# A change to a kernel

A Trainium2 kernel in raw Bass. Each change is traced through the code before it is run; then its result is given, and at the end why.

## The inputs

From the reference program:

~~~python
D_MODEL = 1024
BATCH = 1
SEQ = 256
DEPTH = 2
N_A = DEPTH // 2
N_B = DEPTH - N_A
N_META = 16
A_EXPAND = 128
A_HEADS = D_MODEL // A_EXPAND
A_DV = D_MODEL // A_HEADS
A_CHUNK = 64
B_HEADS = 16
B_HDIM = D_MODEL // B_HEADS
Q_BLOCK = 128
FG_BIAS_INIT = 2.0
D_FF = ((8 * D_MODEL // 3 + 63) // 64) * 64
CONV_W = 3
EPS = 1e-6
N_MIXERS = 2
N_GDN_LAYERS = (DEPTH + N_MIXERS - 1) // N_MIXERS
N_MLA_LAYERS = DEPTH // N_MIXERS
GDN_HEADS = 8
GDN_HEAD_DIM = 128
GDN_KEY_DIM = GDN_HEADS * GDN_HEAD_DIM
GDN_VALUE_DIM = GDN_HEADS * GDN_HEAD_DIM
GDN_CONV = 4
GDN_CHUNK = 64
GDN_IN = 2 * GDN_KEY_DIM + 2 * GDN_VALUE_DIM + 2 * GDN_HEADS
MLA_HEADS = 8
MLA_NOPE = 128
MLA_ROPE = 64
MLA_V = 128
MLA_Q_RANK = 384
MLA_KV_RANK = 256
MLA_IN = MLA_Q_RANK + MLA_KV_RANK + MLA_ROPE
ROPE_THETA = 10000.0
D_FF_2 = ((8 * D_MODEL + 3 * 256 - 1) // (3 * 256)) * 256
N_MOD = 6
_drawn_inputs = setup_inputs
def setup_inputs(seed=0):
    out = dict(first_inputs(seed))
    for name, value in second_inputs(seed + 1).items():
        if name != "x":
            out[name + "_2"] = value
    return out
def setup_inputs(seed=0):
    import zlib
    import numpy as np
    out = dict(_drawn_inputs(seed))
    spreads = {}
    factors = {'ada_b_2': 4.253,
     'norm_mix_g_2': 7.288,
     'norm_ffn_g_2': 5.751,
     'gdn_norm_g_2': 8.0,
     'mla_q_norm_g_2': 8.0,
     'mla_kv_norm_g_2': 8.0,
     'mla_w_uq_2': 2.704}
    for name, (base, spread) in spreads.items():
        noise = np.random.default_rng([zlib.crc32(name.encode()), seed]).standard_normal(out[name].shape)
        drawn = base * np.exp(spread * noise) if base else spread * noise
        out[name] = __import__('jax').numpy.asarray(drawn.astype(out[name].dtype))
    for name, factor in factors.items():
        out[name] = (out[name] * factor).astype(out[name].dtype)
    return out
~~~

## The kernel

This version passes the check below. Parts that the changes do not touch are left out, as marked.

~~~python
from contextlib import ExitStack
import concourse.bass as bass
from concourse import mybir
F32 = mybir.dt.float32
F32R = mybir.dt.float32r
ALU = mybir.AluOpType
ACT = mybir.ActivationFunctionType
AX = mybir.AxisListType
P = 128
D = 1024
KD = D // P
META = 16
SEQ = 256
T1 = META + SEQ
HEADS = 8
FOX_HEADS = 16
FF_TILES = 22
HALF_FF = FF_TILES // 2
CONV_LEAD = 2
EPS = 1e-6
NEG = -1e30
SLOTS = 4
LEAD = 3
ITEM = 16 * P
# ... lines 25 to 64 left out
    def __init__(self, ctx, nc, name):
        self.sem = ctx.enter_context(nc.semaphore(name))
        self.base = 0
    def at(self, n):
        return self.base + n
    def passed(self, n):
        self.base += n
def fused_model(nc, w, params_d, consts_d, hT_d, c_d, pos_d, out_d):
    with ExitStack() as ctx:
        def sbuf(c, name, shape, dt=F32):
            return c.enter_context(nc.sbuf_tensor(name, shape, dt))
# ... lines 76 to 78 left out
        rstd = sbuf(ctx, "rstd", [P, T1])
        std = sbuf(ctx, "std", [P, T1])
        work = sbuf(ctx, "work", [P, KD, T1])
# ... lines 82 to 86 left out
        w_hi = sbuf(ctx, "w_hi", [P, SLOTS, ITEM], F32R)
        w_lo = sbuf(ctx, "w_lo", [P, SLOTS, ITEM], F32R)
        bank = [ctx.enter_context(nc.psum_tensor(f"bank{i}", [P, 512], F32)) for i in range(8)]
        sigs = {}
        def sig(name):
            if name not in sigs:
                sigs[name] = Signal(ctx, nc, name)
            return sigs[name]
        def par(name, i=0, n=1, p0=0, p1=P):
            if isinstance(i, int):
                return params[p0:p1, PCOL[name] + i:PCOL[name] + i + n]
            return params[p0:p1, bass.ds(i + PCOL[name], n)]
        def con(name, c0=0, n=None, p0=0, p1=P):
            n = dict(CONSTS)[name] - c0 if n is None else n
            return consts[p0:p1, CCOL[name] + c0:CCOL[name] + c0 + n]
        ident, ones = con("ident"), con("ones")
        raw_loaded = [ctx.enter_context(nc.semaphore(f"raw_loaded{s}")) for s in range(SLOTS)]
        hi_split = sig("hi_split")
        lo_split = sig("lo_split")
        item_done = sig("item_done")
        item_out = sig("item_out")
        starts, at = {}, 0
# ... lines 109 to 143 left out
        def mod_column(dve, room, a, s, turn):
# ... lines 145 to 155 left out
            dve.tensor_tensor(d, mod_sum[:, s, :], par("ada_b", at, 2), ALU.add).then_inc(mod_made.sem, 1)
        def split_hi(act, r, s, turn, blocks):
            act.wait_ge(raw_loaded[s], (turn + 1) * 16)
            if not isinstance(r, int) or r >= SLOTS:
                act.wait_ge(item_done.sem, r - (SLOTS - 1))
            act.activation(w_hi[:, s, 0:blocks * P], raw[:, s, 0:blocks * P], ACT.Copy).then_inc(hi_split.sem, 1)
        def split_lo(dve, r, s, turn, blocks):
            dve.wait_ge(hi_split.sem, r + 1)
            dve.tensor_tensor(w_lo[:, s, 0:blocks * P], raw[:, s, 0:blocks * P],
                              w_hi[:, s, 0:blocks * P].bitcast(F32), ALU.subtract).then_inc(lo_split.sem, 1)
# ... lines 166 to 172 left out
            cut = max(first, first + n - LEAD)
            each(eng, first, cut, step, head)
            for r in range(cut, first + n):
                step(r, r % SLOTS, r // SLOTS)
        class Product:
# ... lines 178 to 189 stand in the diff
                def hosting(r, s):
                    if limited:
                        return isinstance(r, int) and r - first < hosts * every and (r - first) % every == min(1, every - 1)
                    return (s - first) % SLOTS % every == min(1, every - 1)
                ahead = LEAD + SLOTS
# ... lines 195 to 198 left out
                if sums:
                    act_out = branch_out(name, tiles, sums, squares, halves)
                if resid:
                    act_out, dve_out, dve_late, pool_out = resid.act_out, resid.dve_out, resid.dve_late, resid.pool_out
# ... lines 203 to 213 left out
                def sync(sp):
# ... lines 215 to 226 left out
                    if hosts and room_free:
                        sp.wait_ge(item_done.sem, room_free)
                    if hosts and room_ready:
                        sp.wait_ge(room_ready[0].sem, room_ready[0].at(room_ready[1]))
                    if hosts and mod_first:
                        sp.wait_ge(mod_used.sem, mod_first)
                    for i in range(min(places, hosts)):
                        mod_load(sp, room, mod_first + i, i)
                    cut = max(first, first + n - ahead)
                    each(sp, first, cut, step, head)
                    for r in range(cut, first + n):
# ... lines 238 to 244 stand in the diff
                            split_ahead(act, split_hi, r, s, turn, first + n, blocks)
                        if root and isinstance(r, int) and r == first:
                            root.act_root(act)
                        if act_out:
                            act_out(act, r - first, (s - first) % SLOTS, lambda t: where(r, s, t))
# ... lines 250 to 255 left out
                    if work_free:
                        act.wait_ge(mod_used.sem, work_free)
                    if sqrt_next:
                        act.activation(std[:, 0:1], eps_col[:, 0:1], ACT.Sqrt)
                    if resid:
                        resid.act_first(act, first)
# ... lines 262 to 268 stand in the diff
                            split_ahead(dve, split_lo, r, s, turn, first + n, blocks)
                        if root and isinstance(r, int) and r == first:
                            root.dve_root(dve)
                        if dve_out:
                            dve_out(dve, r - first, (s - first) % SLOTS, lambda t: where(r, s, t))
# ... lines 274 to 292 left out
                def tensor(pe):
                    def both_tiles(r, s):
                        for k in range(k_tiles):
                            pe.wait_ge(x_ready.sem, x_ready.at(x_step * (k // x_pair + 1) + x_off))
                            for t in range(tiles):
                                o = where(r, s, t)[:, 0:width]
                                b = slice((t * k_tiles + k) * P, (t * k_tiles + k + 1) * P)
                                pe.matmul(o, w_hi[:, s, b], x_hi[:, k, cols[0]:cols[1]], start=k == 0, stop=False)
                                pe.matmul(o, w_hi[:, s, b], x_lo[:, k, cols[0]:cols[1]], start=False, stop=False)
# ... lines 302 to 311 stand in the diff
                            pe.wait_ge(item_out.sem, i - 1)
                        elif (s - first) % 2 == 0:
                            pe.wait_ge(item_out.sem, i - 2)
                        k0 = HALF_FF * ((s - first) % 2) if halves else 0
                        both = root and isinstance(r, int) and r == first
# ... lines 317 to 319 left out
                        for t in range(0 if both else tiles):
                            o = where(r, s, t)[:, 0:width]
                            for k in range(opened if isinstance(r, int) and r <= first + 1 else 0, k_tiles):
# ... lines 323 to 326 left out
                                if entry and isinstance(r, int) and r == first and t == 0:
                                    pe.wait_ge(entry.split.sem, entry.split.at(k + 1))
# ... lines 329 to 370 left out
                def passed():
                    if sums:
                        branch_squared.passed(KD)
                        branch_summed.passed(KD)
                    if entry:
                        entry.passed()
                    if resid:
                        resid.passed()
                    for name_, count in signals:
                        sig(name_).passed(count)
                self.sync, self.scalar, self.vector, self.gpsimd, self.tensor = sync, scalar, vector, gpsimd, tensor
                self.passed = passed
        one_room = work[:, :, :].rearrange("p k t -> p (k t)")[:, 0:2 * D].rearrange("p (s t k) -> p s t k", s=1, t=2)
# ... lines 384 to 435 left out
        def item_ready(eng, name, j):
            eng.wait_ge(item_done.sem, j + (starts[name][0] + 1))
# ... lines 438 to 467 left out
                def dve_out(dve, j, s, where):
                    if halves and s % 2 == 0:
                        return
                    item_ready(dve, name, j)
                    for t, at, _ in places(j, s):
                        d = row(h, at, META, T1)
                        dve.scalar_tensor_tensor(d, where(t)[:, 0:SEQ], col(gate, at), d, ALU.mult,
                                                 ALU.add).then_inc(added.sem, 1)
                    dve.wait_ge(added.sem, added.at((j + 1) // 2 if halves else (j + 1) * tiles))
                    dve.sem_inc(item_out.sem, 2 if halves else 1)
# ... lines 478 to 506 left out
                def pe_root(pe):
                    pe.wait_ge(gathered.sem, gathered.at(KD))
                    pe.matmul(bank[7][:, 0:SEQ], ones, total, start=True, stop=True).then_inc(summed.sem, 1)
                def act_root(act):
                    act.wait_ge(summed.sem, summed.at(1))
                    act.activation(std[:, 0:SEQ], bank[7][:, 0:SEQ], ACT.Sqrt, scale=1.0 / D,
                                   bias=eps_col[:, 0:1]).then_inc(rooted.sem, 1)
# ... lines 514 to 521 left out
            def passed(self):
                for s_, n_ in self.counts:
                    s_.passed(n_)
        class NormEntry:
            def __init__(self, src, n, cols, gain, x_hi, x_lo, shift=None, residual=None, stats=True, count=D,
# ... lines 527 to 567 left out
                def dve(dve):
                    roots = [0]
                    def invert():
                        roots[0] += 1
                        dve.wait_ge(std_made.sem, std_made.at(roots[0]))
                        dve.reciprocal(rstd[:, c0:c1], std[:, c0:c1]).then_inc(rstd_made.sem, 1)
                        dve.wait_ge(rstd_made.sem, rstd_made.at(roots[0]))
                    def add(k):
                        dve.wait_ge(weighed.sem, weighed.at(k + 1))
                        dve.tensor_tensor(h[:, k, c0:c1], h[:, k, c0:c1], work[:, k, c0:c1],
                                          ALU.add).then_inc(h_added.sem, 1)
                    def low(k):
                        dve.wait_ge(x_high.sem, x_high.at(k + 1))
                        x = work[:, k, c0:c1] if gain else src(k)
                        hi = x_hi[:, k, x_cols].bitcast(F32)
                        if shift:
                            ins = dve.scalar_tensor_tensor(x_lo[:, k, x_cols], x, shift(k), hi, ALU.add, ALU.subtract)
                        else:
                            ins = dve.tensor_tensor(x_lo[:, k, x_cols], x, hi, ALU.subtract)
                        ins.then_inc(x_split.sem, 1)
# ... lines 588 to 601 left out
                    if stats:
                        if residual:
                            dve.wait_ge(h_added.sem, h_added.at(n))
# ... lines 605 to 615 left out
                def pe(pe):
                    if stats:
                        for k in range(n):
                            pe.wait_ge(squared.sem, squared.at(k + 1))
                            last = pe.matmul(bank[6][:, 0:c1 - c0], ones, work[:, k, c0:c1], start=k == 0,
                                             stop=k == n - 1)
                        last.then_inc(summed.sem, 1)
                self.act, self.dve, self.pe = act, dve, pe
# ... lines 624 to 629 stand in the diff
                         "x_split")
                squared, summed, logged, ready, gated, normed, high, x_split = map(sig, names)
                self.split = x_split
                self.counts = [(s_, n) for s_ in (squared, summed, logged, ready, gated, normed, high, x_split)]
                def act(act):
                    def high_part(k):
                        act.wait_ge(normed.sem, normed.at(k + 1))
                        act.activation(x_hi[:, k, 0:width], work[:, k, 0:width], ACT.Copy).then_inc(high.sem, 1)
                    for k in range(n):
                        act.activation(head_sq[:, k, :], o[:, k, :], ACT.Square).then_inc(squared.sem, 1)
                    for k in range(n):
                        act.wait_ge(summed.sem, summed.at(k + 1))
                        act.activation(head_sq[:, k, :], bank[k][:, 0:width], ACT.Ln, scale=1.0 / P,
                                       bias=eps_col[:, 0:1]).then_inc(logged.sem, 1)
                    for k in range(n):
                        act.wait_ge(logged.sem, logged.at(k + 1))
                        act.activation(head_sq[:, k, :], head_sq[:, k, :], ACT.Exp, scale=-0.5).then_inc(ready.sem, 1)
# ... lines 647 to 650 left out
                def pool(pool):
                    for k in range(n):
                        pool.tensor_tensor(work[:, k, 0:width], o[:, k, :], gate(k), ALU.mult).then_inc(gated.sem, 1)
# ... lines 654 to 658 left out
                def dve(dve):
                    def low(k):
                        dve.wait_ge(high.sem, high.at(k + 1))
                        dve.tensor_tensor(x_lo[:, k, 0:width], work[:, k, 0:width], x_hi[:, k, 0:width].bitcast(F32),
                                          ALU.subtract).then_inc(x_split.sem, 1)
                    def norm(k):
                        dve.wait_ge(ready.sem, ready.at(k + 1))
                        dve.wait_ge(gated.sem, gated.at(k + 1))
                        dve.scalar_tensor_tensor(work[:, k, 0:width], work[:, k, 0:width], gain(k), head_sq[:, k, :],
                                                 ALU.mult, ALU.mult).then_inc(normed.sem, 1)
                    for k in range(n):
                        norm(k)
                        if k >= 2:
                            low(k - 2)
                    low(n - 2)
                    low(n - 1)
                self.act, self.dve, self.pe, self.pool = act, dve, pe, pool
            def passed(self):
                for s_, n_ in self.counts:
                    s_.passed(n_)
        eps_col = sbuf(ctx, "eps_col", [P, 1])
# ... lines 680 to 700 left out
        def modulation_scales(parts):
            with nc.Block() as block:
                @block.vector
                def _(dve):
                    for layer, part, gains in parts:
# ... lines 706 to 779 stand in the diff
            act_s = sbuf(phase, f"act_{name}", [P, 2, SEQ])
            prod = sbuf(phase, f"prod_{name}", [P, 2, SEQ])
            z_made, silued, multiplied, high, halved = (sig(x) for x in ("z_made", "silued", "multiplied", "a_high",
                                                                         "a_split"))
            def dve_out(dve, j, s, where):
                item_ready(dve, name, j)
                if not isinstance(j, int) or j >= 2:
                    dve.wait_ge(silued.sem, silued.at(j - 1))
                    dve.wait_ge(multiplied.sem, multiplied.at(j - 1))
                for t in range(2):
                    dve.tensor_tensor(z[:, 2 * (s % 2) + t, :], where(t)[:, 0:SEQ + 2], rstd[:, 0:SEQ + 2],
                                      ALU.mult).then_inc(z_made.sem, 1)
                dve.wait_ge(z_made.sem, z_made.at(j * 2 + 2))
                dve.sem_inc(item_out.sem, 1)
            def act_out(act, j, s, where):
                act.wait_ge(z_made.sem, z_made.at(j * 2 + 1))
                if not isinstance(j, int) or j >= 2:
                    act.wait_ge(multiplied.sem, multiplied.at(j - 1))
                act.activation(act_s[:, s % 2, :], z[:, 2 * (s % 2), 0:SEQ], ACT.Silu,
                               bias=z[:, 2 * (s % 2), SEQ:SEQ + 1]).then_inc(silued.sem, 1)
            def dve_late(dve, j, s, where):
                dve.wait_ge(silued.sem, silued.at(j + 1))
                if not isinstance(j, int) or j >= 2:
                    dve.wait_ge(halved.sem, halved.at(j - 1))
                up = z[:, 2 * (s % 2) + 1, :]
                dve.scalar_tensor_tensor(prod[:, s % 2, :], up[:, 0:SEQ], up[:, SEQ:SEQ + 1], act_s[:, s % 2, :], ALU.add,
                                         ALU.mult).then_inc(multiplied.sem, 1)
            def pool_out(pool, j, s):
                pool.wait_ge(multiplied.sem, multiplied.at(j + 1))
                hi = a_hi[:, j, :] if isinstance(j, int) else a_hi[:, bass.ds(j, 1), :]
                lo = a_lo[:, j, :] if isinstance(j, int) else a_lo[:, bass.ds(j, 1), :]
                pool.tensor_copy(hi, prod[:, s % 2, :]).then_inc(high.sem, 1)
                pool.wait_ge(high.sem, high.at(j + 1))
                pool.tensor_tensor(lo, prod[:, s % 2, :], hi.bitcast(F32), ALU.subtract).then_inc(halved.sem, 1)
            return Product(name, 2, KD, x_hi, x_lo, (0, SEQ + 2), act_out=act_out, dve_out=dve_out, dve_late=dve_late,
                           pool_out=pool_out, root=root, x_ready=root.split, x_off=1, room=one_room,
                           room_free=room_free,
                           signals=(("z_made", 2 * n), ("silued", n), ("multiplied", n), ("a_high", n), ("a_split", n)))
# ... lines 818 to 824 stand in the diff
            return Product(down, 1, HALF_FF, a_hi, a_lo, (0, SEQ), halves=True, sqrt_next=True, squares=squares, room=room,
                           room_free=starts[down][0], room_ready=(sig("a_split"), FF_TILES), x_ready=sig("a_split"),
                           resid=resid)
        class Hgrn:
            def __init__(self, scope, x_hi, x_lo, q, f, v, g):
                k = work
                tiles = [(0, META), (META, P), (META + P, P)]
# ... lines 832 to 844 left out
                f_made, k_made, logged, summed = sig("f_made"), sig("k_made"), sig("f_logged"), sig("b_summed")
# ... lines 846 to 849 left out
                silued, cleared = sig("gates_silued"), sig("pool_cleared")
# ... lines 851 to 1037 left out
                def scalar(act):
# ... lines 1039 to 1094 left out
                    act.sem_inc(item_out.sem, len(A_ITEMS))
# ... lines 1096 to 1099 left out
                def passed():
                    entry.passed()
                    for s_, n_ in ((lb_max, 3), (cleared, 1), (lb_exp, 1), (lb_done, 4), (half_done, len(turn) // 2),
                                   (copied_out, len(turn)), (f_made, HEADS), (k_made, HEADS), (logged, HEADS),
                                   (summed, HEADS), (exped, 2 * HEADS), (q_in, HEADS), (k_in_made, HEADS),
                                   (diffed, 2 * HEADS), (diff_exped, HEADS), (k_out_made, HEADS), (kept, HEADS),
                                   (turned, HEADS), (copied, HEADS), (masked, HEADS), (ds_done, HEADS),
                                   (stated, n_chunks * HEADS), (o_done, HEADS), (o_out, HEADS), (silued, 1)):
                        s_.passed(n_)
                self.sync, self.scalar, self.vector, self.gpsimd, self.tensor = sync, scalar, vector, gpsimd, tensor
                self.passed = passed
        with ExitStack() as outer:
            qfig = sbuf(outer, "qfig", [P, 4 * KD, T1])
            q, f, v, g = (qfig[:, i * KD:(i + 1) * KD, :] for i in range(4))
            with ExitStack() as phase:
                x_hi, x_lo = sbuf(phase, "x_hi_a", [P, KD, T1], F32R), sbuf(phase, "x_lo_a", [P, KD, T1], F32R)
                run(Hgrn(phase, x_hi, x_lo, q, f, v, g))
            with ExitStack() as phase:
# ... lines 1118 to 1125 stand in the diff
                a_lo = sbuf(phase, f"a_lo_{up}", [P, FF_TILES, width], F32R)
# ... lines 1127 to 1138 stand in the diff
                nt, n_heads, dv = len(chunks), FOX_HEADS, P // 2
                offs = [sum(q0 + qn for q0, qn in chunks[:x]) for x in range(nt)]
                cols = offs[-1] + T1
                pt_off = {1: 0, 2: T1 - META}
                pt_cols = T1 - META + P
# ... lines 1144 to 1156 left out
                high = sbuf(scope, "fox_high", [P, 2, T1], F32R)
                o_part = sbuf(scope, "fox_o_part", [P, 2, T1])
                x_hi, x_lo = sbuf(inner, "x_hi_c", [P, KD, T1], F32R), sbuf(inner, "x_lo_c", [P, KD, T1], F32R)
                low = sbuf(inner, "fox_low", [P, 2, T1], F32R)
                keys_hi = sbuf(inner, "fox_keys_hi", [P, 3, 2, T1], F32R)
                keys_lo = sbuf(inner, "fox_keys_lo", [P, 3, 2, T1], F32R)
                entry = NormEntry(lambda k: h[:, k, :], KD, (0, T1), gain1(1, 0), x_hi, x_lo,
                                  residual=(gain1(0, 3), True))
# ... lines 1165 to 1195 left out
                closing[tile("gate", 0)] = starts["fox_gate"][0]
                opening = {tile(x, 2 * g): starts[f"fox_{x}{g}"][0] for x in "qkv" for g in range(4)}
                opening[tile("gate", 0)] = starts["fox_gate"][0]
# ... lines 1199 to 1243 left out
                            if event == tile("gate", 0):
# ... lines 1245 to 1462 left out
                            tile_taken(act, tile("gate", 0))
# ... lines 1464 to 1509 left out
                def passed():
                    entry.passed()
                    for s_, n_ in ((half_done, len(halves)), (copied_out, len(copies)), (made_high, 2 * KD),
                                   (made_low, 2 * KD), (stacked, 12 * KD), (kv_made, KD), (x_read, KD - 1), (kv_high, KD),
                                   (kv_split, KD), (a_step, 3), (c_step, 4), (mask_made, 4), (ones_set, 1), (scored, n_heads),
                                   (maxed, nt * n_heads), (exped, nt * n_heads), (scaled, nt * n_heads),
                                   (added, nt * n_heads), (inverted, nt * n_heads), (p_turned, n_heads),
                                   (pt_copied, n_heads), (pv_done, n_heads), (o_out, n_heads // 2),
                                   (o_split, n_heads)):
                        s_.passed(n_)
                self.sync, self.scalar, self.vector, self.gpsimd, self.tensor = sync, scalar, vector, gpsimd, tensor
                self.passed = passed
        class Gdn:
            def __init__(self, scope, qkvg, both, entry, x_hi, x_lo):
# ... lines 1524 to 1541 left out
                G, B, R, BR = 0, 32, 64, 96
# ... lines 1543 to 1575 left out
                def at(pos, kind, *args):
                    plan.append((round(pos, 3), len(plan), kind, args))
# ... lines 1578 to 1745 left out
                        pe.wait_ge(t_new.sem, t_new.at(nth["update", (u, l)] + 1))
# ... lines 1747 to 1769 left out
                        pe.wait_ge(t_new.sem, t_new.at(nth["update", (u, levels - 1)] + 1))
# ... lines 1771 to 1854 left out
                            dve.tensor_tensor_scan(rows[G:G + H, c], con("ones", p1=H), room(3, 0, H)[:, c], 0.0, ALU.mult,
                                                   ALU.add).then_inc(d_step.sem, 1)
# ... lines 1857 to 2103 left out
        class Mla:
            def __init__(self, scope, angles, positions, z, xq_hi, xq_lo, o_hi, o_lo, squares):
                f = starts["mla_in"][0]
                first = starts[MLA_ITEMS[0]][0]
                H, C = HEADS, P
# ... lines 2109 to 2186 left out
                def weigh(dve, t, gain, rstd_row):
                    dve.scalar_tensor_tensor(latent[t], latent[t], gain, rstd_row, ALU.mult, ALU.mult).then_inc(weighed.sem, 1)
# ... lines 2189 to 2379 left out
                def scalar(act):
# ... lines 2381 to 2432 left out
                    act.sem_inc(item_out.sem, len(MLA_ITEMS))
                def passed():
                    for s_, n_ in ((pos_in, 16), (angled, 11), (sined_, 2), (z_made, 6), (l_made, 6), (squared, 5), (summed, 5),
                                   (rooted, 2), (inverted, 2), (weighed, 5), (high, 5), (split, 5), (unit_done, 7),
                                   (unit_out, 14), (rotated, 5), (sined, 5), (cosined, 5), (rope_summed, 5), (scored, H),
                                   (added, 2 * H), (maxed, 2 * H), (exped, 2 * H), (sum_inverted, H), (scaled, 2 * H),
                                   (p_turned, H), (pt_copied, H), (pv_done, H), (o_high, H), (o_split, H)):
                        s_.passed(n_)
# ... lines 2441 to 2444 left out
        late = (META - CONV_LEAD, T1)
        real = (META, T1)
        with ExitStack() as outer:
            heads = sbuf(outer, "fox_heads", [P, KD, 2, T1], F32R)
            with ExitStack() as inner:
                fox = Fox(outer, inner, heads)
            with ExitStack() as inner:
                room = mod_room(inner, "b_out")
                squares = sbuf(inner, "branch_sq_b_out", [P, 4, T1])
                b_out = Product("b_out", 2, KD, heads[:, :, 0, :], heads[:, :, 1, :], late, sums=late, sqrt_next=True,
# ... lines 2455 to 2461 stand in the diff
            pair_room = sbuf(scope, "coupling_inverse", [P, 4 * D])
            both = pair_room[:, :].rearrange("p (a n c) -> p a n c", a=2, c=P)
            qkvg = sbuf(scope, "qkvg", [P, 4 * HEADS, SEQ])
            x_hi, x_lo = sbuf(scope, "x_hi_e", [P, KD, SEQ], F32R), sbuf(scope, "x_lo_e", [P, KD, SEQ], F32R)
            entry = NormEntry(lambda k: h[:, k, META:T1], KD, real, modcol(0, 1), x_hi, x_lo, x_at=0,
                              shift=modcol(0, 0), residual=(gain1(1, 3), True))
            gdn = Gdn(scope, qkvg, both, entry, x_hi, x_lo)
        with ExitStack() as scope:
            z_hi, z_lo = (sbuf(scope, n, [P, KD, SEQ + 2], F32R) for n in ("z_hi", "z_lo"))
            squares = sbuf(scope, "residual_sq", [P, 2, SEQ])
            with ExitStack() as phase:
                a_hi, a_lo = (sbuf(phase, n, [P, FF_TILES, SEQ], F32R) for n in ("a_hi_gu0", "a_lo_gu0"))
# ... lines 2474 to 2481 left out
            with ExitStack() as phase:
# ... lines 2483 to 2489 left out
                mla_in = Product("mla_in", 2, KD, z_hi, z_lo, (0, SEQ + 2), act_out=mla.latent_act, dve_out=mla.latent_dve,
                                 root=res2, x_ready=res2.split, x_off=1, before=mla.load_positions,
                                 between=mla.latent_sums)
                run(gdn, gdn_out, gu0, dn0, mla_in, mla)
            a_hi, a_lo = (sbuf(scope, n, [P, FF_TILES, SEQ], F32R) for n in ("a_hi_gu1", "a_lo_gu1"))
# ... lines 2495 to 2540 left out
    both = np.stack([fa.reshape(D, FF_TILES, P), fb.reshape(D, FF_TILES, P)], axis=2)
# ... lines 2542 to 2576 left out
    def put(name, v, at=0):
# ... lines 2578 to 2643 left out
~~~

## The check

Each version is built for the chip and then run in the instruction-level simulator with its race detector on. The run must end, and the outputs must be finite and agree with the reference within bounds. A version can fail by a data race, a semaphore race, a deadlock, NaN or inf, wrong values, a read of memory that it has not written, or a refusal by the build. The simulator fills memory that was never written with NaN and refuses most reads of bytes that still belong to an earlier tile.

## Change 1, to the kernel above

~~~diff
--- before.py
+++ after.py
@@ -178,12 +178,16 @@
             def __init__(self, name, tiles, k_tiles, x_hi, x_lo, cols, act_out=None, dve_out=None, pool_out=None,
                          halves=False, signals=(), dve_late=None, act_late=None, entry=None, sums=None,
                          sqrt_next=False, room=None, room_free=None, room_ready=None, squares=None, x_ready=None, x_step=1, x_pair=1, x_off=0,
-                         resid=None, root=None, work_free=None, before=None, between=None, opened=0):
+                         resid=None, root=None, work_free=None, before=None, between=None, opened=0, paired=False, groups=2):
                 first, n, blocks = starts[name]
                 width = cols[1] - cols[0]
                 def where(r, s, t):
+                    if halves and groups == 4:
+                        return bank[4 + ((s - first) % SLOTS) // 2]
                     if halves:
                         return bank[4 * (first % 2) + ((s - first) % SLOTS) // 2]
+                    if groups == 4:
+                        return bank[2 * ((s - first) % SLOTS) + t]
                     return bank[4 * ((s + (1 if opened else 0)) % 2) + t]
                 mod_first, every, hosts = MOD_HOSTS.get(name, (0, 0, 0))
                 limited = not hosts or hosts * every < n
@@ -238,7 +242,7 @@
                         step(r, r % SLOTS, r // SLOTS)
                 def scalar(act):
                     def step(r, s, turn):
-                        early = not act_late or isinstance(r, int) and r == first + n - 1
+                        early = not act_late or isinstance(r, int) and (r == first + n - 1 or paired and r == first)
                         if resid and isinstance(r, int) and r == first + n - 1:
                             early = False
                         if early:
@@ -262,7 +266,7 @@
                     steps(act, name, step, head)
                 def vector(dve):
                     def step(r, s, turn):
-                        early = not act_late or isinstance(r, int) and r == first + n - 1
+                        early = not act_late or isinstance(r, int) and (r == first + n - 1 or paired and r == first)
                         if resid and isinstance(r, int) and r == first + n - 1:
                             early = False
                         if early:
@@ -302,10 +306,39 @@
                                 last = pe.matmul(o, w_lo[:, s, b], x_hi[:, k, cols[0]:cols[1]], start=False,
                                                  stop=k == k_tiles - 1)
                         return last
+                    def first_two():
+                        lag = 2
+                        pe.wait_ge(lo_split.sem, first + 1)
+                        for m in range(k_tiles + lag):
+                            if m == lag:
+                                pe.wait_ge(lo_split.sem, first + 2)
+                            if m < k_tiles:
+                                pe.wait_ge(entry.split.sem, entry.split.at(m + 1))
+                            for i, kk in ((0, m), (1, m - lag)):
+                                if not 0 <= kk < k_tiles:
+                                    continue
+                                s = (first + i) % SLOTS
+                                for t in range(tiles):
+                                    o = where(first + i, s, t)[:, 0:width]
+                                    b = slice((t * k_tiles + kk) * P, (t * k_tiles + kk + 1) * P)
+                                    pe.matmul(o, w_hi[:, s, b], x_hi[:, kk, cols[0]:cols[1]], start=kk == 0, stop=False)
+                                    pe.matmul(o, w_hi[:, s, b], x_lo[:, kk, cols[0]:cols[1]], start=False, stop=False)
+                                    last = pe.matmul(o, w_lo[:, s, b], x_hi[:, kk, cols[0]:cols[1]], start=False,
+                                                     stop=kk == k_tiles - 1)
+                                if kk == k_tiles - 1:
+                                    last.then_inc(item_done.sem, 1)
+                            if m == k_tiles:
+                                root.pe_root(pe)
                     def step(r, s, turn):
                         i = r
+                        if paired and isinstance(r, int) and r <= first + 1:
+                            if r == first:
+                                first_two()
+                            return
                         pe.wait_ge(lo_split.sem, i + 1)
-                        if not halves:
+                        if groups == 4 and not halves:
+                            pe.wait_ge(item_out.sem, max(i - 3, first + 1) if isinstance(i, int) else i - 3)
+                        elif not halves:
                             if not isinstance(i, int) or i >= 2:
                                 pe.wait_ge(item_out.sem, i - 1)
                         elif isinstance(i, int) and i <= first + 1:
@@ -624,6 +657,67 @@
             def passed(self):
                 for s_, n_ in self.counts:
                     s_.passed(n_)
+        class BranchEntry:
+            def __init__(self, cols, weight, gain, x_hi, x_lo):
+                names = ("std_made", "rstd_made", "weighed", "h_added", "squared", "gathered", "summed", "x_high", "x_split")
+                std_made, rstd_made, weighed, h_added, squared, gathered, summed, x_high, x_split = map(sig, names)
+                c0, c1 = cols
+                width = c1 - c0
+                total = std[:, c0:c1]
+                self.split, self.gathered = x_split, gathered
+                self.counts = ((std_made, 2), (rstd_made, 2), (weighed, KD), (h_added, KD), (squared, KD), (gathered, KD),
+                               (summed, 1), (x_high, KD), (x_split, KD))
+                def act(act):
+                    act.activation(std[:, c0:c1], bank[7][:, 0:width], ACT.Sqrt, scale=1.0 / D,
+                                   bias=eps_col[:, 0:1]).then_inc(std_made.sem, 1)
+                    for k in range(KD):
+                        act.wait_ge(h_added.sem, h_added.at(k + 1))
+                        act.activation(x_hi[:, k, c0:c1], h[:, k, c0:c1], ACT.Copy, scale=gain(k)).then_inc(x_high.sem, 1)
+                        act.activation(work[:, k, c0:c1], h[:, k, c0:c1], ACT.Square).then_inc(squared.sem, 1)
+                def act_root(act):
+                    act.wait_ge(summed.sem, summed.at(1))
+                    act.activation(std[:, c0:c1], bank[7][:, 0:width], ACT.Sqrt, scale=1.0 / D,
+                                   bias=eps_col[:, 0:1]).then_inc(std_made.sem, 1)
+                def invert(dve, n):
+                    dve.wait_ge(std_made.sem, std_made.at(n))
+                    dve.reciprocal(rstd[:, c0:c1], std[:, c0:c1]).then_inc(rstd_made.sem, 1)
+                    dve.wait_ge(rstd_made.sem, rstd_made.at(n))
+                def dve(dve):
+                    def weigh(k):
+                        dve.scalar_tensor_tensor(work[:, k, c0:c1], work[:, k, c0:c1], weight(k), rstd[:, c0:c1],
+                                                 ALU.mult, ALU.mult).then_inc(weighed.sem, 1)
+                    def add(k):
+                        dve.wait_ge(weighed.sem, weighed.at(k + 1))
+                        dve.tensor_tensor(h[:, k, c0:c1], h[:, k, c0:c1], work[:, k, c0:c1], ALU.add).then_inc(h_added.sem, 1)
+                    def low(k):
+                        dve.wait_ge(x_high.sem, x_high.at(k + 1))
+                        dve.scalar_tensor_tensor(x_lo[:, k, c0:c1], h[:, k, c0:c1], gain(k), x_hi[:, k, c0:c1].bitcast(F32),
+                                                 ALU.mult, ALU.subtract).then_inc(x_split.sem, 1)
+                    invert(dve, 1)
+                    weigh(0)
+                    add(0)
+                    for k in range(1, KD):
+                        weigh(k)
+                        low(k - 1)
+                        add(k)
+                    low(KD - 1)
+                def pool(pool):
+                    for k in range(KD):
+                        pool.wait_ge(squared.sem, squared.at(k + 1))
+                        if k == 0:
+                            pool.tensor_copy(total, work[:, 0, c0:c1]).then_inc(gathered.sem, 1)
+                        else:
+                            pool.wait_ge(gathered.sem, gathered.at(k))
+                            pool.tensor_tensor(total, total, work[:, k, c0:c1], ALU.add).then_inc(gathered.sem, 1)
+                def pe_root(pe):
+                    pe.wait_ge(gathered.sem, gathered.at(KD))
+                    pe.matmul(bank[7][:, 0:width], ones, total, start=True, stop=True).then_inc(summed.sem, 1)
+                self.act, self.dve, self.pool, self.pe = act, dve, pool, lambda pe: None
+                self.act_root, self.pe_root = act_root, pe_root
+                self.dve_root = lambda dve: invert(dve, 2)
+            def passed(self):
+                for s_, n_ in self.counts:
+                    s_.passed(n_)
         class HeadNormEntry:
             def __init__(self, o, n, width, gain, gate, x_hi, x_lo, head_sq):
                 names = ("head_squared", "head_summed", "head_logged", "head_rstd", "head_gated", "head_normed", "x_high",
@@ -706,74 +800,75 @@
                         dve.scalar_tensor_tensor(mod[:, layer, part, :], mod[:, layer, part, :], 1.0,
                                                  par(gains, layer * KD, KD), ALU.add, ALU.mult)
         gain1 = lambda layer, i: (lambda k: par("gains", (4 * layer + i) * KD + k))
-        def up_product(layer, x_hi, x_lo, a_hi, a_lo, cols, up, conv, phase, entry):
-            lead = 0 if cols[0] == 0 else CONV_LEAD * conv
+        def up_product(layer, x_hi, x_lo, a_hi, a_lo, cols, up, phase, entry):
+            lead = 0 if cols[0] == 0 else CONV_LEAD
             width_in = cols[1] - cols[0]
             width = width_in - lead
-            gate = sbuf(phase, f"gate_{up}", [P, 2, width])
-            value = sbuf(phase, f"value_{up}", [P, 2, width])
+            c0, c1 = cols
+            z = sbuf(phase, f"z_{up}", [P, 2, width_in])
+            tap1 = sbuf(phase, f"tap1_{up}", [P, 2, width])
+            conv = sbuf(phase, f"conv_{up}", [P, 2, 2, width])
             act_s = sbuf(phase, f"act_{up}", [P, 2, width])
-            tapped, conved, silued, multiplied, high, halved = (sig("tapped"), sig("conved"), sig("silued"),
-                                                                sig("multiplied"), sig("a_high"), sig("a_split"))
+            prod = sbuf(phase, f"prod_{up}", [P, 2, width])
+            z_made, tapped, added, conved, silued, multiplied, high, halved = (
+                sig(x) for x in ("z_made", "tapped", "taps_added", "conved", "silued", "multiplied", "a_high", "a_split"))
             first, n, _ = starts[up]
-            taps = 4 if conv else 0
+            skip = lambda back: max(0, back - lead)
+            def weight(j, tap, t):
+                return par("conv", j + ((layer * 3 + tap) * 2 + t) * FF_TILES)
+            def dve_out(dve, j, s, where):
+                item_ready(dve, up, j)
+                if not isinstance(j, int) or j >= 1:
+                    dve.wait_ge(tapped.sem, tapped.at(j * 4))
+                    dve.wait_ge(conved.sem, conved.at(j * 2))
+                for t in range(2):
+                    dve.tensor_tensor(z[:, t, :], where(t)[:, 0:width_in], rstd[:, c0:c1], ALU.mult).then_inc(z_made.sem, 1)
+                dve.wait_ge(z_made.sem, z_made.at(j * 2 + 2))
+                dve.sem_inc(item_out.sem, 1)
             def act_out(act, j, s, where):
-                item_ready(act, up, j)
-                if not conv:
-                    return
-                if not isinstance(j, int) or j >= 2:
-                    act.wait_ge(multiplied.sem, multiplied.at(j - 1))
-                for t, dst in ((0, gate), (1, value)):
-                    act.activation(dst[:, s % 2, :], where(t)[:, lead:width_in], ACT.Copy,
-                                   scale=par("conv", j + ((layer * 3 + 2) * 2 + t) * FF_TILES)).then_inc(tapped.sem, 1)
-            def dve_out(dve, j, s, where):
-                if not conv:
-                    return
-                for tap in (1, 0):
-                    back = 2 - tap
-                    skip = max(0, back - lead)
-                    for t, dst in ((0, gate), (1, value)):
-                        if tap == 1:
-                            dve.wait_ge(tapped.sem, tapped.at(j * 2 + (t + 1)))
-                        else:
-                            dve.wait_ge(conved.sem, conved.at(j * 4 + (t + 1)))
-                        d = dst[:, s % 2, skip:width]
-                        last = dve.scalar_tensor_tensor(
-                            d, where(t)[:, lead + skip - back:width_in - back],
-                            par("conv", j + ((layer * 3 + tap) * 2 + t) * FF_TILES), d, ALU.mult, ALU.add)
-                        last.then_inc(conved.sem, 1)
+                for t in range(2):
+                    act.wait_ge(z_made.sem, z_made.at(j * 2 + (t + 1)))
+                    if t == 0 and (not isinstance(j, int) or j >= 1):
+                        act.wait_ge(added.sem, added.at(j * 2))
+                    if t == 0 and (not isinstance(j, int) or j >= 2):
+                        act.wait_ge(multiplied.sem, multiplied.at(j - 1))
+                    act.activation(conv[:, s % 2, t, :], z[:, t, lead:width_in], ACT.Copy,
+                                   scale=weight(j, 2, t)).then_inc(tapped.sem, 1)
+                    act.activation(tap1[:, t, skip(1):width], z[:, t, lead + skip(1) - 1:width_in - 1], ACT.Copy,
+                                   scale=weight(j, 1, t)).then_inc(tapped.sem, 1)
+            def dve_conv(dve, j, s, where):
+                for t in range(2):
+                    dve.wait_ge(added.sem, added.at(j * 2 + (t + 1)))
+                    d = conv[:, s % 2, t, skip(2):width]
+                    dve.scalar_tensor_tensor(d, z[:, t, lead + skip(2) - 2:width_in - 2], weight(j, 0, t), d, ALU.mult,
+                                             ALU.add).then_inc(conved.sem, 1)
             def act_late(act, j, s, where):
-                if conv:
-                    act.wait_ge(conved.sem, conved.at(j * 4 + 3))
-                if not isinstance(j, int) or j >= 2:
-                    act.wait_ge(multiplied.sem, multiplied.at(j - 1))
-                src = gate[:, s % 2, :] if conv else where(0)[:, 0:width]
-                act.activation(act_s[:, s % 2, :], src, ACT.Silu).then_inc(silued.sem, 1)
+                act.wait_ge(conved.sem, conved.at(j * 2 + 1))
+                act.activation(act_s[:, s % 2, :], conv[:, s % 2, 0, :], ACT.Silu).then_inc(silued.sem, 1)
             def dve_late(dve, j, s, where):
+                dve_conv(dve, j, s, where)
                 dve.wait_ge(silued.sem, silued.at(j + 1))
-                if conv:
-                    dve.wait_ge(conved.sem, conved.at(j * 4 + 4))
+                dve.wait_ge(conved.sem, conved.at(j * 2 + 2))
                 if not isinstance(j, int) or j >= 2:
                     dve.wait_ge(halved.sem, halved.at(j - 1))
-                src = value[:, s % 2, :] if conv else where(1)[:, 0:width]
-                dve.tensor_tensor(prod[:, s % 2, :], act_s[:, s % 2, :], src, ALU.mult).then_inc(multiplied.sem, 1)
+                dve.tensor_tensor(prod[:, s % 2, :], act_s[:, s % 2, :], conv[:, s % 2, 1, :],
+                                  ALU.mult).then_inc(multiplied.sem, 1)
             def pool_out(pool, j, s):
+                for t in range(2):
+                    pool.wait_ge(tapped.sem, tapped.at(j * 4 + (2 * t + 2)))
+                    d = conv[:, s % 2, t, skip(1):width]
+                    pool.tensor_tensor(d, d, tap1[:, t, skip(1):width], ALU.add).then_inc(added.sem, 1)
                 pool.wait_ge(multiplied.sem, multiplied.at(j + 1))
                 hi = a_hi[:, j, :] if isinstance(j, int) else a_hi[:, bass.ds(j, 1), :]
                 lo = a_lo[:, j, :] if isinstance(j, int) else a_lo[:, bass.ds(j, 1), :]
                 pool.tensor_copy(hi, prod[:, s % 2, :]).then_inc(high.sem, 1)
                 pool.wait_ge(high.sem, high.at(j + 1))
                 pool.tensor_tensor(lo, prod[:, s % 2, :], hi.bitcast(F32), ALU.subtract).then_inc(halved.sem, 1)
-            prod = sbuf(phase, f"prod_{up}", [P, 2, width])
-            def dve_conv(dve, j, s, where):
-                dve_out(dve, j, s, where)
-                dve.wait_ge(conved.sem, conved.at(j * 4 + 4))
-                dve.sem_inc(item_out.sem, 1)
-            return Product(up, 2, KD, x_hi, x_lo, cols, act_out=act_out, dve_out=dve_conv, pool_out=pool_out,
-                           act_late=act_late, dve_late=dve_late, entry=entry, room=one_room,
-                           room_ready=(entry.split, KD),
-                           signals=(("tapped", 2 * n), ("conved", 4 * n), ("silued", n), ("multiplied", n),
-                                    ("a_high", n), ("a_split", n)))
+            return Product(up, 2, KD, x_hi, x_lo, cols, act_out=act_out, dve_out=dve_out, pool_out=pool_out,
+                           act_late=act_late, dve_late=dve_late, entry=entry, root=entry, paired=True, groups=4,
+                           room=one_room, room_ready=(entry.gathered, KD),
+                           signals=(("z_made", 2 * n), ("tapped", 4 * n), ("taps_added", 2 * n), ("conved", 2 * n),
+                                    ("silued", n), ("multiplied", n), ("a_high", n), ("a_split", n)))
         def gated_product(name, x_hi, x_lo, a_hi, a_lo, phase, root, room_free):
             first, n, _ = starts[name]
             z = sbuf(phase, f"z_{name}", [P, 4, SEQ + 2])
@@ -818,7 +913,7 @@
         def down_product(down, a_hi, a_lo, out, scope):
             room = mod_room(scope, down)
             squares = sbuf(scope, f"branch_sq_{down}", [P, 4, T1])
-            return Product(down, 1, HALF_FF, a_hi, a_lo, (0, out[1] - out[0]), halves=True, sums=out, sqrt_next=True,
+            return Product(down, 1, HALF_FF, a_hi, a_lo, (0, out[1] - out[0]), halves=True, groups=4, sums=out, sqrt_next=True,
                            squares=squares, room=room, room_free=starts[down][0], x_ready=sig("a_split"),
                            work_free=MOD_HOSTS[down][0])
         def streamed_down(down, a_hi, a_lo, resid, squares, room=None):
@@ -1118,8 +1213,8 @@
                 x_hi, x_lo = sbuf(phase, "x_hi_b", [P, KD, T1], F32R), sbuf(phase, "x_lo_b", [P, KD, T1], F32R)
                 entry = HeadNormEntry(v, HEADS, T1, lambda k: par("head_norm", k), lambda k: g[:, k, :], x_hi, x_lo, q)
                 product("a_out", 2, KD, x_hi, x_lo, (0, T1), entry=entry, sums=(0, T1), sqrt_next=True)
-        def ffn_layer(layer, cols, gain, up, down, residual, conv, shift=None):
-            width = cols[1] - cols[0] - (CONV_LEAD if conv and cols[0] else 0)
+        def ffn_layer(layer, cols, gain, up, down, weight):
+            width = cols[1] - cols[0] - (CONV_LEAD if cols[0] else 0)
             out = (cols[1] - width, cols[1])
             with ExitStack() as phase:
                 a_hi = sbuf(phase, f"a_hi_{up}", [P, FF_TILES, width], F32R)
@@ -1127,12 +1222,11 @@
                 with ExitStack() as inner:
                     x_hi = sbuf(inner, f"x_hi_{up}", [P, KD, T1], F32R)
                     x_lo = sbuf(inner, f"x_lo_{up}", [P, KD, T1], F32R)
-                    entry = NormEntry(lambda k: h[:, k, cols[0]:cols[1]], KD, cols, gain, x_hi, x_lo, shift=shift,
-                                      residual=residual)
-                    first_part = up_product(layer, x_hi, x_lo, a_hi, a_lo, cols, up, conv, inner, entry)
+                    entry = BranchEntry(cols, weight, gain, x_hi, x_lo)
+                    first_part = up_product(layer, x_hi, x_lo, a_hi, a_lo, cols, up, inner, entry)
                 with ExitStack() as inner:
                     run(first_part, down_product(down, a_hi, a_lo, out, inner))
-        ffn_layer(0, (0, T1), gain1(0, 2), "up0", "down0", (gain1(0, 1), True), 1)
+        ffn_layer(0, (0, T1), gain1(0, 2), "up0", "down0", gain1(0, 1))
         class Fox:
             def __init__(self, scope, inner, heads):
                 chunks = [(0, META), (META, P), (META + P, P)]
@@ -2455,7 +2549,7 @@
                                 room=room, room_free=starts["b_out"][0], squares=squares, x_ready=fox.split, x_step=2, opened=KD - 1)
                 fox.next_product = b_out
                 run(fox, b_out)
-        ffn_layer(1, late, gain1(1, 2), "up1", "down1", (gain1(1, 1), True), 1)
+        ffn_layer(1, late, gain1(1, 2), "up1", "down1", gain1(1, 1))
         modulation_scales(((0, 1, "norm_mix"), (0, 4, "norm_ffn"), (1, 1, "norm_mix")))
         modcol = lambda layer, part: (lambda k: mod[:, layer, part, k:k + 1])
         with ExitStack() as scope:
~~~

### Trace

1. Hunks, in order.
   - `Product` gains `paired` and `groups`. `where` gets new bank maps: `2*((s-first)%4)+t` for plain items, and 4 or 5 for halves.
   - `scalar` and `vector`: `early` also holds at `r == first` when paired.
   - `tensor`: adds `first_two` and a new `item_out` wait for `groups == 4`.
   - New `BranchEntry`, on `std`, `rstd`, `work`, `h`, bank 7 and nine signals.
   - `up_product` rewritten: buffers z, tap1, conv, act_s, prod; signals `z_made`, `taps_added` and others; room gated by `entry.gathered`.
   - `down_product` gets `groups=4`. `ffn_layer` and its two calls take `weight`.

2. Bank map for up0 (n = 22). Indices 0,1,2,3 use banks 0/1, 2/3, 4/5, 6/7, and index 4 returns to 0/1. For i = first+4 the wait is `item_out >= i-3 = first+1`, so index 0 is out. For i = first+10 it is first+7, so index 6, the previous owner of the same banks, is out. The last, i = first+21, waits for first+18, so index 17 (banks 2/3) is out. The only reader of `where` is now `dve_out`, which waits `z_made.at(j*2+2)` before `sem_inc(item_out.sem, 1)`. Bank reuse is ordered.

3. Does index 3 overwrite bank 7 while the norm still needs it? For an int i = first+3 the wait is `max(i-3, first+1) = first+1`. That count needs `dve_out(0)`, which follows `dve_root`, which waits `std_made.at(2)`, raised by the ACT read of bank 7. The read is over. With a register i the wait would be only `first`. The length of `head` is in left-out lines. The `max` arm only has effect if indices 2 and 3 are unrolled, but that is not proof.

4. Handover to down0, F = first of down. Up's indices 18 to 21 hold banks 4/5, 6/7, 0/1, 2/3. Down items 0,1 use bank 4 and items 2,3 bank 5. At i = F the wait is `item_out >= F-1`: index 20 is out, hence index 18. At F+1 the wait is F, so all of up is out. At F+4 it is F+2, so the first pair has left bank 4. Any branch-sum matmul in bank 7 comes after a finished pair, thus after index 19 is out.

5. `first_two` by hand. m=0,1 run item 0 on k=0,1. At m=2 `lo_split >= first+2` is waited, then item 0 k=2 and item 1 k=0. At m=7 item 0 ends and raises `item_done`. At m=8 item 1 runs k=6, then `pe_root`. At m=9 item 1 runs k=7 and raises `item_done`. Each item has start at kk=0 and stop at kk=7, with its tiles in separate banks 0 to 3, so no start flag clears another group's bits; the Trainium skill's PSUM page limits that clearing to one bank × the written quadrants. x_hi and x_lo for kk are covered by `entry.split.at(m+1)`, because item 1 lags.

6. Does the root close a cycle? PE needs lo splits for first and first+1, which the LEAD of 3 gives to steps before this product. ACT at `r == first` splits item first+3, needing `item_done >= first`, already met, then waits `summed`. DVE does the same, then waits `std_made` 2. `summed` needs `gathered` 8, from Pool, from ACT squares in the entry, before any step. PE step first+2 waits `item_out` first+1 only after `pe_root`. No cycle appears. Whether the late split is skipped when early is true lies in left-out lines that already served the last item.

7. `BranchEntry` bytes. ACT reads bank 7 into std; `invert(1)` makes rstd and waits for it. `weigh(k)` then `add(k)` waits `weighed.at(k+1)`. ACT waits `h_added`, reads h, writes x_hi, and squares into work[k], whose earlier reader was that add. `low(k-1)` waits `x_high.at(k)`, which carries `h_added` too.

8. `total` is std itself. Could Pool overwrite std before the reciprocal reads it? Pool waits `squared` 1, from `h_added` 1, after DVE waited `rstd_made` 1. The reciprocal is finished. Then PE reads total, and `act_root` writes std after `summed` 1. Reciprocal 2 writes rstd after every weigh, each waited through `weighed`. PE's write of bank 7 follows ACT's first read through `squared`. Each Pool add waits `gathered.at(k)`, covering its in-place sum.

9. The entry assumes the branch's sum lies in bank 7 columns 0:width. The branch-sum code is left out. The output ranges (0,T1) and `late` do match the widths 272 and 258. Likewise, the call of `entry.pool` is in left-out lines; `HeadNormEntry` has a `pool` too and needs it called to raise `head_gated`.

10. The modulation room overlays work elements 0 to 2047, tiles 0 to 7. Its gate is `gathered` 8: Pool has read all squares, every add is earlier, and `low` now reads h rather than work. No reader of the entry's data in work remains.

11. Arithmetic. x_hi + x_lo = h·gain; the product times rstd per column gives W·(norm(h)·gain), since rstd depends on the column only. z includes the lead columns. Layer 0: tap1 takes z 0:271 into 1:272, tap0 takes 0:270 into 2:272. Layer 1, lead 2: z 2:258, 1:257 and 0:256, each 256 wide. Weights 2, 1, 0 match the old taps. tap1 column 0 of layer 0 is never written, and Pool starts at `skip(1)=1`.

12. Reuse of z, single-buffered. At j=1 `dve_out` waits `tapped` 4 and `conved` 2, all z readers of j=0. This needs `dve_late(0)` in the same step; its call is left out. The `where` lambda and same-j signature suggest it, and any lag would have to be visible there.

13. Reuse of conv, tap1, act_s. `act_out(j)` waits `added` 2j before rewriting tap1, and `multiplied` j-1 before conv[s%2]. The latter also frees act_s for `act_late(j)`, replacing the removed wait. Pool waits `tapped` 4j+2, then 4j+4: conv and tap1 of each t. DVE waits `added` 2j+1 and 2j+2; Silu waits `conved` 2j+1, which carries ACT's own column 0. prod reuse keeps `halved.at(j-1)`. At the last, j=21, totals are z_made 44, tapped 88, taps_added 44, conved 44, equal to `signals`.

14. Legality. Pool touches SBUF only. DVE takes one PSUM input, with rstd from SBUF. Copy with a column scale was already used. Buffers grow from 4 to 6 units of 2·272·4 = 2176 B, +4352 B for up0; the total cannot be formed. `passed` counts root once, since `entry` and `root` are one object and only `entry.passed()` is called. `std_made` 2 and `gathered` 8 match.

15. No fault follows from the printed lines. The riskiest access is index 3's write to bank 7, closed by `max(i - 3, first + 1)` when that step is unrolled. Next is z's reuse, closed by `conved.at(j * 2)`. Residual risk is in the unseen head length, late order and space. The forecast is a pass.

Verdict before the run: it passes the check (chance of passing: 77 in 100).

### Result

The version passed the check.

## Why change 1 passed

A near version failed with a data race:

~~~text
PsumBankConflict: PSUM bank conflict (core 0): PE WRITE(bank7) and the earlier Activation READ(bank7) both use PSUM bank 7, partitions 0-31, and nothing orders them: the earlier instruction is Activation instruction #223 and engine PE is only synchronized with Activation instructions through #222.
Prior Instruction I-2474 : ACT Activation wait:S[summed]>=2 out=[dt.float32@std_set:[[272, 128], [1, 272]]] in=[dt.float32@bank7_set:[[512, 128], [1, 272]], dt.float32@eps_col_set:[[1, 128], [1, 1]], 0.0009765625, 0] func=ActivationFunctionType.Sqrt  update:S[std_made]++1
[cut]
~~~

From that version to this one:

~~~diff
--- before.py
+++ after.py
@@ -184,9 +184,9 @@
                 def where(r, s, t):
                     if halves and groups == 4:
-                        return bank[2 * (first % SLOTS) + ((s - first) % SLOTS) // 2]
+                        return bank[4 + ((s - first) % SLOTS) // 2]
                     if halves:
                         return bank[4 * (first % 2) + ((s - first) % SLOTS) // 2]
                     if groups == 4:
-                        return bank[2 * (s % SLOTS) + t]
+                        return bank[2 * ((s - first) % SLOTS) + t]
                     return bank[4 * ((s + (1 if opened else 0)) % 2) + t]
                 mod_first, every, hosts = MOD_HOSTS.get(name, (0, 0, 0))
@@ -338,5 +338,5 @@
                         pe.wait_ge(lo_split.sem, i + 1)
                         if groups == 4 and not halves:
-                            pe.wait_ge(item_out.sem, i - 3)
+                            pe.wait_ge(item_out.sem, max(i - 3, first + 1) if isinstance(i, int) else i - 3)
                         elif not halves:
                             if not isinstance(i, int) or i >= 2:
~~~

The weakest point is bank 7, shared by the second norm's sum and by one item of the four-deep rotation. `pe_root` writes the bank and `act_root` reads it. That read raises `std_made`, `dve_root` waits for `std_made.at(2)`, and only then can `dve_out` of item 0 bring `item_out` to `first + 1`. `bank[2 * ((s - first) % SLOTS) + t]` puts the first use of bank 7 at index 3. `max(i - 3, first + 1)` makes that item wait for `first + 1`, where `i - 3` gives only `first`.

The near version waited for `i - 3` and chose banks by `s % SLOTS`, so which index first met bank 7 depended on `first % SLOTS`. Its message shows a PE write to bank 7 unordered with an ACT Sqrt that waits `summed` >= 2, updates `std_made` and reads 272 columns: the root read in up0. The exact PE writer is cut. It is likely an item matmul with too low a wait, or one of item 1 after `pe_root`, depending on `first % 4`, which is not printed. Either half of the fix alone was not run.

The rule comes from the PSUM skill page and the message: two engines on one bank and quadrant must be ordered.

On a chip. No chip run of this version is shown, and a pass in the simulator leaves that open.

The trace in hindsight. The forecast was right. Step 3 decided it: it carried `item_out` first+1 back through `dve_root` and `std_made.at(2)` to the ACT read. Recounted: index 3 would otherwise wait only for `first`, the rotation waits of step 2, the handover of step 4, signal totals 44, 88, 44, 44, and 4352 B of growth. Steps 3, 6, 9 and 12 rested partly on left-out lines (head length, late splits, the `entry.pool` call and bank 7 handover, the order of `dve_late`). The pass settles these for this build, along with step 14's open space total.

To carry over. When a product's bank rotation is widened onto a bank that a norm entry also uses, find the first item to land there and check that its wait implies the norm's read has finished, since a plain reuse distance covers only earlier items.
